# A change to a kernel

A Trainium2 kernel in Tile for eight cores. Each change is traced through the code before it is run; then its result is given, and at the end why.

## The inputs

From the reference program:

~~~python
D_MODEL = 1024
BATCH = 1
SEQ = 512
DEPTH = 1
DA_HEADS = 4
DA_QK_DIM = 64
DA_V_DIM = 2 * DA_QK_DIM
SB_HEADS = 8
SB_DIM = 64
DIL_PAIRS = ((128, 1), (512, 4), (2048, 16))
DIL_GROUPS = len(DIL_PAIRS)
DIL_HEADS_PER_GROUP = 4
DIL_HEADS = DIL_GROUPS * DIL_HEADS_PER_GROUP
DIL_DIM = 128
N_BRANCHES = 3
Q_BLOCK = 128
D_FF = 4 * D_MODEL
PLE_DIM = 256
REL_BUCKETS = 32
REL_MAX_DIST = 2048
BIAS_HEADS = DA_HEADS + DIL_HEADS
DEEPNORM_ALPHA = (2 * DEPTH) ** 0.25
DEEPNORM_BETA = (8 * DEPTH) ** -0.25
LN_EPS = 1e-5
RMS_EPS = 1e-5
IN_SIZES = (
    DA_HEADS * 2 * DA_QK_DIM, DA_HEADS * 2 * DA_QK_DIM, DA_HEADS * DA_V_DIM,
    SB_HEADS * SB_DIM, SB_HEADS * SB_DIM, SB_HEADS * SB_DIM,
    DIL_HEADS * DIL_DIM, DIL_HEADS * DIL_DIM, DIL_HEADS * DIL_DIM,
    N_BRANCHES * D_MODEL,
)
VALUE_SLOTS = (2, 5, 8)
IN_COLS = sum(IN_SIZES)
DA_OUT = DA_HEADS * DA_V_DIM
SB_OUT = SB_HEADS * SB_DIM
DIL_OUT = DIL_HEADS_PER_GROUP * DIL_DIM
def setup_float32(seed: int = 0) -> dict:
    key = jax.random.key(0)
    ks = jax.random.split(key, 20)
    f32 = jnp.float32
    nrm = lambda k, shape, s: jax.random.normal(k, shape, f32) * s
    col_scale = jnp.concatenate([jnp.full((s,), DEEPNORM_BETA if idx in VALUE_SLOTS else 1.0, f32)
                                 for idx, s in enumerate(IN_SIZES)])
    return {
        "x": nrm(ks[0], (BATCH, SEQ, D_MODEL), 1.0),
        "p": nrm(ks[1], (DEPTH, BATCH, SEQ, PLE_DIM), 1.0),
        "w_in": nrm(ks[2], (DEPTH, D_MODEL, IN_COLS), D_MODEL ** -0.5) * col_scale,
        "da_lambda": nrm(ks[3], (DEPTH, 4, DA_QK_DIM), 0.1),
        "da_norm": 1.0 + nrm(ks[4], (DEPTH, DA_V_DIM), 0.02),
        "w_branch_da": nrm(ks[5], (DEPTH, DA_OUT, D_MODEL), DA_OUT ** -0.5),
        "w_branch_sb": nrm(ks[6], (DEPTH, SB_OUT, D_MODEL), SB_OUT ** -0.5),
        "w_branch_dil": nrm(ks[7], (DEPTH, DIL_OUT, D_MODEL), DIL_OUT ** -0.5),
        "w_out": nrm(ks[8], (DEPTH, D_MODEL, D_MODEL), D_MODEL ** -0.5 * DEEPNORM_BETA),
        "ln1_g": 1.0 + nrm(ks[9], (DEPTH, D_MODEL), 0.02),
        "ln1_b": nrm(ks[10], (DEPTH, D_MODEL), 0.02),
        "w_up": nrm(ks[11], (DEPTH, D_MODEL, D_FF), D_MODEL ** -0.5),
        "w_down": nrm(ks[12], (DEPTH, D_FF, D_MODEL), D_FF ** -0.5 * DEEPNORM_BETA),
        "w_ple_gate": nrm(ks[13], (DEPTH, D_MODEL, D_MODEL), D_MODEL ** -0.5),
        "w_ple": nrm(ks[14], (DEPTH, PLE_DIM, D_MODEL), PLE_DIM ** -0.5 * DEEPNORM_BETA),
        "ln2_g": 1.0 + nrm(ks[15], (DEPTH, D_MODEL), 0.02),
        "ln2_b": nrm(ks[16], (DEPTH, D_MODEL), 0.02),
        "rel_bias": nrm(ks[17], (REL_BUCKETS, BIAS_HEADS), 0.3),
    }
def setup_float32(seed=0):
    import zlib
    import numpy as np
    out = dict(_drawn_inputs(seed))
    spreads = {}
    factors = {'da_lambda': 8.0,
     'da_norm': 22.946,
     'ln1_g': 2.783,
     'ln1_b': 2.817,
     'ln2_g': 8.232,
     'ln2_b': 8.189,
     'w_branch_dil': 3.966}
    for name, (base, spread) in spreads.items():
        noise = np.random.default_rng([zlib.crc32(name.encode()), seed]).standard_normal(out[name].shape)
        drawn = base * np.exp(spread * noise) if base else spread * noise
        out[name] = __import__('jax').numpy.asarray(drawn.astype(out[name].dtype))
    for name, factor in factors.items():
        out[name] = (out[name] * factor).astype(out[name].dtype)
    return out
def setup_inputs():
    return {k: jnp.asarray(v).astype(jnp.bfloat16) for k, v in setup_float32(0).items()}
~~~

## The kernel

This version passes the check below. Parts that the changes do not touch are left out, as marked.

~~~python
import math
import ml_dtypes
import numpy as np
import concourse.bass as bass
from concourse import mybir
BF = mybir.dt.bfloat16
F32 = mybir.dt.float32
ACT = mybir.ActivationFunctionType
ALU = mybir.AluOpType
AX = mybir.AxisListType
ALPHA = 2.0 ** 0.25
NEG = -30000.0
LN_EPS = 1e-5
RMS_EPS = 1e-5
LAM_INIT = 0.8 - 0.6 * math.exp(0.0)
def input_shard_spec():
    c8 = ("core_a", "core_b", "hbm")
    return {
        "p": (None, None, c8, None),
        "w_up": (None, None, c8),
        "w_down": (None, c8, None),
    }
def _bucket(d):
    d = np.maximum(d, 0)
    lr = np.log(np.maximum(d, 1).astype(np.float32) / np.float32(16)) / np.float32(math.log(2048 / 16))
    large = 16 + (lr.astype(np.float32) * np.float32(16)).astype(np.int32)
    return np.where(d < 16, d, np.minimum(large, 31))
def _onehot(dist, valid):
    n = len(dist)
    oh = np.zeros((33, n), np.float32)
    b = np.where(valid, _bucket(dist), 32)
    oh[b, np.arange(n)] = 1.0
    return oh
def _consts():
    i = np.arange(128)
    eye = np.eye(128)
    flip = eye[::-1]
    neg_l = np.where(i[:, None] >= i[None, :], -1.0, 0.0)
    neg_1 = -np.ones((128, 128))
    mask = np.where(i[:, None] >= i[None, :], NEG, 0.0)
    mean = np.full((128, 128), 1.0 / 1024)
    a_hi = float(ml_dtypes.bfloat16(ALPHA))
    a_lo = ALPHA - a_hi
    c = np.concatenate([eye, flip, neg_l, neg_1, mask, mean, eye * a_hi, eye * a_lo], axis=1).astype(ml_dtypes.bfloat16)
    pair = np.where((i[:, None] % 32) == (i[None, :] % 32), 0.25, 0.0).astype(np.float32)
    z = np.arange(770)
    d = 511 - z
    oh_da = _onehot(d, d >= 0)
    oh_g0 = _onehot(d, (d >= 0) & (d <= 128))
    oh_nat = np.stack([oh_da, oh_g0], axis=1).astype(ml_dtypes.bfloat16)
    z = np.arange(384)
    s = 255 - z
    oh_g1 = _onehot(2 * s, (s >= 0) & (s % 2 == 0))
    oh_g2 = _onehot(2 * s, (s >= 0) & (s % 8 == 0))
    oh_own = np.concatenate([oh_g1, oh_g2], axis=1).astype(ml_dtypes.bfloat16)
    return c, pair, oh_nat, oh_own
def kernel(tc, ins, outs):
    nc = tc.nc
# ... lines 59 to 67 left out
    with (
# ... lines 69 to 73 left out
        tc.tile_pool(name="dr", bufs=1, space=bass.MemoryType.DRAM) as dr,
    ):
        def bank(name, shape=(128, 512), dt=F32):
            return ps.tile(list(shape), dt, name=name, tag="pj")
        def small(name, shape=(128, 512), dt=F32):
            return ps1.tile(list(shape), dt, name=name, tag="sm")
        def wide(name):
            return ps2.tile([128, 512], F32, name=name + "a", tag="za"), ps2.tile([128, 1024], F32, name=name + "b", tag="zb")
        x_sb = sb.tile([128, 4, 1024], BF, name="x_sb", tag="B")
        cst = sb.tile([128, 8 * 128], BF, name="cst")
        eye, flip, neg_l, neg_1, maskn, meanm, eye_ah, eye_al = (cst[:, k * 128:(k + 1) * 128] for k in range(8))
        oho = sb.tile([33, 768], BF, name="oho")
        ohn = sb.tile([33, 2, 768], BF, name="ohn", tag="I")
        rbf = sb.tile([33, 16], BF, name="rbf")
        rb4 = sb.tile([33, 4, 4], BF, name="rb4")
        w_sb = sb.tile([128, 8, 3, 64], BF, name="w_sb", tag="H")
# ... lines 90 to 105 left out
        for s in range(3):
            sp.dma_start(out=w_sb[:, :, s], in_=wv[:, :, bass.ds(pid * 64 + (1536 + s * 512), 64)])
        sp.dma_start(out=ohn[:], in_=ohn_d[:, :, bass.ds(1 - par, 768)])
        sp.dma_start(out=cst[:, 128:], in_=c_d[:, 128:])
# ... lines 110 to 112 left out
        w_gt = sb.tile([128, 8, 384], BF, name="w_gt", tag="E")
        sp.dma_start(out=w_gt[:], in_=wv[:, :, bass.ds(pid * 384 + 7680, 384)])
        w_da = sb.tile([128, 3, 8, 128], BF, name="w_da", tag="D")
        for s in (1, 0, 2):
            sp.dma_start(out=w_da[:, s], in_=wv[:, :, bass.ds(head * 128 + s * 512, 128)])
        w_dl = sb.tile([128, 9, 8, 128], BF, name="w_dl", tag="A")
        def load_dl(s, g):
            sp.dma_start(out=w_dl[:, s * 3 + g], in_=wv[:, :, bass.ds(head * 128 + (3072 + s * 1536 + g * 512), 128)])
        load_dl(1, 0)
        load_dl(2, 0)
        lam_t = sb.tile([128, 4, 64], BF, name="lam_t")
        sp.dma_start(out=lam_t[:].rearrange("p a b -> p (a b)"), in_=ins["da_lambda"][0:1].rearrange("o a b -> o (a b)").to_broadcast([128, 256]))
        ng_t = sb.tile([128, 1], BF, name="ng_t")
# ... lines 126 to 129 left out
        xo = sb.tile([64, 1024], BF, name="xo")
        sp.dma_start(out=xo[:], in_=x_in[0][bass.ds(pid * 64, 64), :])
        p_t = sb.tile([64, 256], BF, name="p_t")
        sp.dma_start(out=p_t[:], in_=ins["p"][0, 0])
        ln1 = sb.tile([128, 2, 8], BF, name="ln1")
# ... lines 135 to 137 left out
        ln2 = sb.tile([128, 2, 256], BF, name="ln2")
# ... lines 139 to 141 left out
        pair = sb.tile([128, 128], F32, name="pair")
        sp.dma_start(out=pair[:], in_=pair_d[:, :])
        w_br = []
        w_o = sb.tile([128, 8, 1024], BF, name="w_o")
        wov = ins["w_out"][0].rearrange("(k p) n -> p k n", p=128)
        for nm in ("w_branch_sb", "w_branch_da", "w_branch_dil"):
            t_ = sb.tile([128, 4, 1024], BF, name=nm)
# ... lines 149 to 154 left out
        w_pl = sb.tile([128, 2, 1024], BF, name="w_pl")
        for k in range(2):
            sp.dma_start(out=w_pl[:, k], in_=ins["w_ple"][0].rearrange("(k p) n -> p k n", p=128)[:, k])
        w_u = sb.tile([128, 8, 512], BF, name="w_u", tag="B")
        for k in range(4):
            sp.dma_start(out=w_u[:, 2 * k:2 * k + 2], in_=ins["w_up"][0].rearrange("(k p) n -> p k n", p=128)[:, 2 * k:2 * k + 2])
        epsc = sb.tile([128, 2], F32, name="epsc")
        pool_e.memset(epsc[:, 0:1], RMS_EPS)
        pool_e.memset(epsc[:, 1:2], LN_EPS)
        sel = sb.tile([2, 2], F32, name="sel")
        sel_d = nc.inline_tensor(np.array([[-1.0, 0.0], [0.0, 1.0]], np.float32), name="c_sel")
        sp.dma_start(out=sel[:], in_=sel_d[:, :])
        onef = sb.tile([1, 1], F32, name="onef")
        pool_e.memset(onef[:], 1.0)
        sb_src = sb.tile([128, 8, 64], BF, name="sb_src")
        sb_rec = sb.tile([128, 8, 64], BF, name="sb_rec")
        da_src = sb.tile([128, 8, 32], BF, name="da_src")
        da_rec = sb.tile([128, 8, 32], BF, name="da_rec")
        dl_src = sb.tile([128, 8, 32], BF, name="dl_src")
        dl_rec = sb.tile([128, 8, 32], BF, name="dl_rec")
        g_src = sb.tile([128, 8, 3, 64], BF, name="g_src")
        g_rec = sb.tile([128, 8, 3, 64], BF, name="g_rec")
        x1_src = sb.tile([128, 8, 64], BF, name="x1_src")
        y_all = sb.tile([128, 2, 8, 4, 64], BF, name="y_all")
        st_src = sb.tile([2, 64], BF, name="st_src")
        st_all = sb.tile([128, 8, 64], BF, name="st_all")
        pool_e.memset(st_all[:], 0.0)
        ln1z = sb.tile([128, 8, 128], BF, name="ln1z")
        pool_e.memset(ln1z[:], 0.0)
        c_rec = sb.tile([128, 2, 8, 256], BF, name="c_rec")
        o_src = sb.tile([128, 2, 256], BF, name="o_src")
        o_all = sb.tile([128, 2, 8, 256], BF, name="o_all")
        with tc.collective(
            replica_groups=groups,
            shared_outs=[sb_rec[:], da_rec[:], dl_rec[:], g_rec[:], y_all[:], st_all[0:2], c_rec[:], o_all[:]],
            sems=17,
        ) as cc:
            def a2a(k, dst, src, pat):
                inc = cc.remote_dma_broadcast_einops(dst, src, remote_sem=cc.sems[k], rearrange=pat)
                cc.wait_inc(cc.sems[k], inc, acquire=[dst])
            def ag(k, dst, src, pat):
                inc = cc.remote_dma_broadcast_einops(dst, src, remote_sem=cc.sems[k], repeat=pat)
                cc.wait_inc(cc.sems[k], inc, acquire=[dst])
            def proj(dst, w, rhs):
                for k in range(8):
                    pe.matmul(dst, lhsT=w[:, k], rhs=rhs[:, k, :], start=(k == 0), stop=(k == 7))
            def projv(dst, xs, lo, w):
                for k in range(8):
                    pe.matmul(dst, lhsT=xs[:, k, lo:lo + 128], rhs=w[:, k, :], start=(k == 0), stop=(k == 7))
            with tc.manual_schedule():
                xT = sb.tile([128, 8, 512], BF, name="xT", tag="C")
                xw = sb.tile([128, 8, 256], BF, name="xw", tag="G")
                for t in range(4):
                    tp = bank(f"tp{t}", (128, 8, 128), BF)
                    for k in range(8):
                        pe.transpose(tp[:, k, :], x_sb[:, t, k * 128:(k + 1) * 128], eye)
                    dve.tensor_copy(xT[:, 0:4, t * 128:(t + 1) * 128], tp[:, 0:4, :])
                    act.copy(xT[:, 4:8, t * 128:(t + 1) * 128], tp[:, 4:8, :])
                    pool_e.tensor_copy(xw[:, :, t * 64:(t + 1) * 64], xT[:, :, bass.ds(ppar + t * 128, 64, step=2)])
                ln_s = sb.tile([4, 768], BF, name="ln_s", tag="F")
                for n, (lo, hi) in enumerate(((0, 384), (384, 768))):
                    lb = small(f"lb{n}")
                    srcs = [(0, ohn[:, 0, lo:hi]), (1, ohn[:, 1, lo:hi])]
                    if n == 0:
                        srcs += [(2, oho[:, 0:384]), (3, oho[:, 384:768])]
                    for q, (g, s_) in enumerate(srcs):
                        pe.matmul(lb[:4, 0:384], lhsT=rb4[:, g], rhs=s_, start=(q == 0), stop=(q == len(srcs) - 1))
                    dve.tensor_copy(ln_s[:, lo:hi], lb[:4, 0:384])
                ln_d = dr.tile([4, 768], BF, name="ln_d")
                pool_e.dma_start(out=ln_d[:], in_=ln_s[:])
                tda = sb.tile([128, 512], BF, name="tda")
                tdl = sb.tile([128, 896], BF, name="tdl")
                lt, l0 = ln_d[:].tensor, ln_d[:].offset
                pool_e.dma_start(out=tda[:], in_=bass.AP(lt, l0, [[2, 128], [1, 512]]))
                pool_e.dma_start(out=tdl[:, 0:384], in_=bass.AP(lt, l0 + 768 + 128, [[2, 128], [1, 384]]))
                pool_e.dma_start(out=tdl[:, 384:640], in_=bass.AP(lt, l0 + 2 * 768, [[1, 128], [1, 256]]))
                pool_e.dma_start(out=tdl[:, 640:896], in_=bass.AP(lt, l0 + 3 * 768, [[1, 128], [1, 256]]))
                lm = sb.tile([128, 2, 64], F32, name="lm")
                lam4 = lam_t[:].rearrange("p (a two) b -> p a two b", two=2)
                pool_e.tensor_tensor(lm[:], lam4[:, :, 0, :], lam4[:, :, 1, :], ALU.mult)
                sq = sb.tile([64, 512], BF, name="sq")
                sk = sb.tile([64, 512], BF, name="sk")
                sv = sb.tile([128, 4, 64], BF, name="sv")
                b_q = bank("sbqk")
                proj(b_q[:], w_sb[:, :, 0:2, :].rearrange("p k s f -> p k (s f)"), xT)
                act.mul(sq[:], b_q[0:64], 0.125)
                dve.tensor_copy(sk[:], b_q[64:128])
                b_v = bank("sbv", (128, 4, 64))
                for t in range(4):
                    projv(b_v[:, t, :], xT, t * 128, w_sb[:, :, 2])
                dve.tensor_copy(sv[:], b_v[:])
                def gate(j):
                    gp = bank(f"gp{j}")
                    proj(gp[:], w_gt[:, :, j * 128:(j + 1) * 128], xT)
                    return gp
                def gate_act(j, gp):
                    ge = wk.tile([128, 512], F32, name="ge", tag="f32w")
                    act.activation(ge[:], gp[:], ACT.Exp, scale=-1.0)
                    act.activation(ge[:], ge[:], ACT.Ln, bias=1.0)
                    act.activation(g_src[:, :, j, :], ge[:].rearrange("p (s f) -> p s f", s=8), ACT.Exp, scale=-1.0)
# ... lines 255 to 257 left out
                def zslice(o_, n):
                    return za[:, o_:o_ + n] if o_ < 512 else zb[:, o_ - 512:o_ - 512 + n]
                for i in (0, 1, 3, 2):
                    o_, w_ = zoff[i], 512 - 128 * i
                    pe.matmul(zslice(o_, w_), lhsT=sk[:, i * 128:(i + 1) * 128], rhs=sq[:, i * 128:], start=(i != 3), stop=False, skip_group_check=True)
                    pe.matmul(zslice(o_, 128), lhsT=eye, rhs=maskn, start=False, stop=False, skip_group_check=True)
                zm = sb.tile([128, 1280], F32, name="zm", tag="J")
                spb = sb.tile([128, 1280], BF, name="spb")
                parts = (slice(0, 512), slice(512, 1280))
                zp = (za[:, :], zb[:, 0:768])
                for sl, z_ in zip(parts, zp):
# ... lines 269 to 275 left out
                for i in range(4):
                    for j in range(i, 4):
                        w_ = 512 - 128 * j
                        o_ = zoff[i] + (j - i) * 128
                        pe.matmul(zslice(o_, w_), lhsT=(neg_l if j == i else neg_1), rhs=spb[:, zoff[j]:zoff[j] + w_], start=False, stop=True, skip_group_check=True)
                aT = sb.tile([128, 1280], BF, name="aT")
                for sl, z_ in zip(parts, zp):
# ... lines 283 to 285 left out
                dq = sb.tile([128, 256], BF, name="dq")
                dk = sb.tile([128, 2, 512], BF, name="dk")
                pool_e.memset(dk[64:128, 0], 0.0)
                pool_e.memset(dk[0:64, 1], 0.0)
                dv = sb.tile([128, 4, 128], BF, name="dv")
                b_k = bank("dak")
                proj(b_k[:], w_da[:, 1], xT)
                dve.tensor_copy(dk[0:64, 0], b_k[0:64])
                dve.tensor_copy(dk[64:128, 1], b_k[64:128])
                b_ = bank("daq")
                proj(b_[:, :256], w_da[:, 0], xw)
                dve.tensor_scalar_mul(dq[:], b_[:, :256], 0.125)
                b_ = bank("dav", (128, 4, 128))
                for t in range(4):
                    projv(b_[:, t, :], xT, t * 128, w_da[:, 2])
                dve.tensor_copy(dv[:], b_[:])
                so = small("so", (128, 4, 64))
                for t in range(4):
                    for i in range(t + 1):
                        lo = zoff[i] + (t - i) * 128
                        pe.matmul(so[:, t, :], lhsT=aT[:, lo:lo + 128], rhs=sv[:, i, :], start=(i == 0), stop=(i == t))
                so2 = sb.tile([128, 4, 2, 64], BF, name="so2")
                dve.tensor_copy(so2[:, :, 0, :], so[:])
                act.copy(so2[:, :, 1, :], so[:])
                da_a, da_b = wide("das")
                dview = {(0, 0): (0, 256), (0, 1): (256, 256), (1, 0): (512, 512), (1, 1): (1024, 512)}
                dsl = {}
                for (qt, m), (o_, w_) in dview.items():
                    d_ = dsl[qt, m] = da_a[:, o_:o_ + w_] if qt == 0 else da_b[:, o_ - 512:o_ - 512 + w_]
                    pe.matmul(d_, lhsT=flip, rhs=tda[:, 512 - w_:512], start=True, stop=False)
                    pe.matmul(d_, lhsT=dq[:, qt * 128:(qt + 1) * 128], rhs=dk[:, m, :w_], start=False, stop=True)
                dmx = sb.tile([128, 4], F32, name="dmx")
                dsum = sb.tile([128, 4], F32, name="dsum")
                dpr = sb.tile([128, 1536], BF, name="dpr", tag="J2")
                dve.reduce_max(dmx[:, 0:2], da_a[:].rearrange("p (m k) -> p m k", m=2), axis=AX.X, negate=True)
                dve.reduce_max(dmx[:, 2:4], da_b[:].rearrange("p (m k) -> p m k", m=2), axis=AX.X, negate=True)
                for n, (key, (o_, w_)) in enumerate(dview.items()):
                    act.activation(dpr[:, o_:o_ + w_], dsl[key], ACT.Exp, bias=dmx[:, n:n + 1], accum_out=dsum[:, n:n + 1])
                lms = sb.tile([128, 2], F32, name="lms")
                dve.reduce_sum(lms[:], lm[:], axis=AX.X)
                act.activation(lms[:], lms[:], ACT.Exp)
                nlam = sb.tile([128, 1], F32, name="nlam")
                dve.tensor_tensor(nlam[:], lms[:, 1:2], lms[:, 0:1], ALU.subtract)
                dve.tensor_scalar_add(nlam[:], nlam[:], -LAM_INIT)
                ng = sb.tile([128, 1], F32, name="ng")
                dve.tensor_scalar_mul(ng[:], ng_t[:], 1.0 - LAM_INIT)
                lq = sb.tile([128, 3, 256], BF, name="lq")
                lk0 = sb.tile([128, 512], BF, name="lk0")
                lk = sb.tile([128, 2, 256], BF, name="lk")
                lv0 = sb.tile([128, 4, 128], BF, name="lv0")
                lv = sb.tile([128, 2, 2, 128], BF, name="lv")
                LS = 128 ** -0.5
                b_ = bank("lk0")
                proj(b_[:], w_dl[:, 3], xT)
                dve.tensor_copy(lk0[:], b_[:])
# ... lines 341 to 345 left out
                ln1f = sb.tile([128, 8], F32, name="ln1f")
# ... lines 347 to 349 left out
                g1x = sb.tile([128, 2, 8, 64], BF, name="g1x", tag="I")
# ... lines 351 to 380 left out
                lmx = sb.tile([128, 2], F32, name="lmx")
                lsum = sb.tile([128, 2], F32, name="lsum")
                lpr = sb.tile([128, 1408], BF, name="lpr", tag="J")
                dpt = sb.tile([128, 12, 128], BF, name="dpt", tag="PT")
                def dapt(n0, nb):
                    tps = small(f"dpt{n0}", (128, nb, 128), BF)
                    for n in range(nb):
                        pe.transpose(tps[:, n, :], dpr[:, (n0 + n) * 128:(n0 + n + 1) * 128], eye)
                    return tps
                lspan = ((0, 512), (512, 1408))
                def dil_max(qt):
                    dve.reduce_max(lmx[:, qt:qt + 1], lsx[qt], axis=AX.X, negate=True)
                def dil_exp(qt):
                    a, b = lspan[qt]
                    act.activation(lpr[:, a:b], lsx[qt], ACT.Exp, bias=lmx[:, qt:qt + 1], accum_out=lsum[:, qt:qt + 1])
                r_ = sb.tile([128, 4], F32, name="r_")
                dve.reciprocal(r_[:], dsum[:])
                dve.tensor_scalar(r_[:, 1:4:2], r_[:, 1:4:2], nlam[:], None, ALU.mult)
                rl = sb.tile([128, 2], F32, name="rl")
# ... lines 400 to 413 left out
                for qt in range(2):
                    for m in range(2):
                        nb = 2 * (qt + 1)
                        n0 = (4 if qt else 0) + m * nb
                        for n in range(nb):
                            pe.matmul(dop[:, qt, m, :], lhsT=dpt[:, n0 + n, :], rhs=dv[:, n, :], start=(n == 0), stop=(n == nb - 1))
                t1 = sb.tile([128, 2, 128], F32, name="t1")
                of = sb.tile([128, 2, 128], F32, name="of")
                ss = sb.tile([128, 2], F32, name="ss")
                ob = sb.tile([128, 2, 128], BF, name="ob")
                def da_mix(qt):
                    dve.tensor_scalar(t1[:, qt], dop[:, qt, 1], r_[:, 2 * qt + 1:2 * qt + 2], None, ALU.mult)
                    dve.scalar_tensor_tensor(of[:, qt], dop[:, qt, 0], r_[:, 2 * qt:2 * qt + 1], t1[:, qt], ALU.mult, ALU.add)
                def da_sq(qt):
                    act.activation(t1[:, qt], of[:, qt], ACT.Square, accum_out=ss[:, qt:qt + 1])
                lpt = sb.tile([128, 11, 128], BF, name="lpt", tag="J2")
                def dilpt(n0, nb):
                    tps = small(f"lpt{n0}", (128, nb, 128), BF)
                    for n in range(nb):
                        pe.transpose(tps[:, n, :], lpr[:, (n0 + n) * 128:(n0 + n + 1) * 128], eye)
                    return tps
                tps = dilpt(0, 4)
                da_mix(0)
                act.copy(lpt[:, 0:4], tps[:])
                da_sq(0)
                mp = bank("mp", (128, 8, 64))
                for k in range(8):
                    pe.matmul(mp[:, k, :], lhsT=xo[:, k * 128:(k + 1) * 128], rhs=eye_ah[:64, :64], start=(k == 0), stop=False, skip_group_check=True)
                    pe.matmul(mp[:, k, :], lhsT=xo[:, k * 128:(k + 1) * 128], rhs=eye_al[:64, :64], start=False, stop=False, skip_group_check=True)
                tps = dilpt(4, 7)
                dve.tensor_copy(lpt[:, 4:8], tps[:, 0:4])
                act.copy(lpt[:, 8:11], tps[:, 4:7])
                da_mix(1)
                da_sq(1)
# ... lines 448 to 450 left out
                sbm = sb.tile([128, 4, 64], BF, name="sbm")
                rv = sb_rec[:].rearrange("p (k two) f -> p k two f", two=2)
                pool_e.tensor_copy(sbm[0:64], rv[0:64, :, 0, :])
                pool_e.tensor_copy(sbm[64:128], rv[64:128, :, 1, :])
                dar = da_rec[:].rearrange("p (h two) v -> p h v two", two=2)
                dlr = dl_rec[:].rearrange("p (h two) v -> p h v two", two=2)
                gv = g_rec[:].rearrange("p r j f -> p (r j) f")
                def branch(b, rhs_):
                    ep = bank(f"ep{b}", (128, 8, 64))
                    mg = sb.tile([128, 8, 64], BF, name=f"mg{b}")
                    gb = (1, 0, 2)[b] * 8
                    for j in range(8):
                        for k in range(4):
                            pe.matmul(ep[:, j, :], lhsT=w_br[b][:, k, j * 128:(j + 1) * 128], rhs=rhs_[:, k], start=(k == 0), stop=(k == 3))
                    return ep, mg, gb
                def merge(ep, mg, gb):
                    for hf in range(2):
                        hs = slice(hf * 4, hf * 4 + 4)
                        dve.tensor_tensor(mg[:, hs], ep[:, hs], gv[:, gb + hf * 4:gb + hf * 4 + 4], ALU.mult)
                    return mg
                def wout(mg, hf, last=False):
                    for j in range(8):
                        for k in range(hf * 4, hf * 4 + 4):
                            pe.matmul(mp[:, j, :], lhsT=w_o[:, k, j * 128:(j + 1) * 128], rhs=mg[:, k, :], start=False, stop=last and k == 7, skip_group_check=True)
                br0 = branch(0, sbm[:])
                vs = [lv0[:, 0], lv0[:, 1], lv[:, 0, 0], lv[:, 1, 0],
                      lv0[:, 1], lv0[:, 2], lv0[:, 3], lv[:, 0, 0], lv[:, 0, 1], lv[:, 1, 0], lv[:, 1, 1]]
                lo_ = small("lo", (128, 2, 128))
                for qt, (n0, nb) in enumerate(((0, 4), (4, 7))):
                    for n in range(nb):
                        pe.matmul(lo_[:, qt, :], lhsT=lpt[:, n0 + n, :], rhs=vs[n0 + n], start=(n == 0), stop=(n == nb - 1))
                obl = sb.tile([128, 2, 128], BF, name="obl")
                for qt in range(2):
                    dve.tensor_scalar(ob[:, qt], of[:, qt], ss[:, qt:qt + 1], None, ALU.mult)
                ot = small("dot", (128, 256), BF)
                for qt in range(2):
                    pe.transpose(ot[:, qt * 128:(qt + 1) * 128], ob[:, qt], eye)
                act.mul(da_src[:].rearrange("p a b -> p (a b)"), ot[:], ng[:])
                a2a(1, da_rec[:], da_src[:], "R p S f -> S p R f")
                mg0 = merge(*br0)
                for qt in range(2):
                    dve.tensor_scalar(obl[:, qt], lo_[:, qt], rl[:, qt:qt + 1], None, ALU.mult)
                wout(mg0, 0)
                ot = small("lot", (128, 256), BF)
                for qt in range(2):
                    pe.transpose(ot[:, qt * 128:(qt + 1) * 128], obl[:, qt], eye)
                dve.tensor_copy(dl_src[:].rearrange("p a b -> p (a b)"), ot[:])
                a2a(2, dl_rec[:], dl_src[:], "R p S f -> S p R f")
                wout(mg0, 1)
                w_us = sb.tile([128, 8, 512], BF, name="w_us", tag="C")
                for k in range(8):
                    act.mul(w_us[:, k], w_u[:, k], ln1f[:, k:k + 1])
                def pquarter(dst, lhs, rhs, n, t):
                    for k in range(n):
                        for qc in range(4):
                            pe.matmul(dst[qc * 32:(qc + 1) * 32, t * 256:(t + 1) * 256], lhsT=lhs[:, k, t * 32:(t + 1) * 32], rhs=rhs[:, k, qc * 256:(qc + 1) * 256],
                                      start=(k == 0 and t == 0), stop=(k == n - 1), skip_group_check=True)
                pT_p = small("pT_p", (128, 2, 64), BF)
                for k in range(2):
                    pe.transpose(pT_p[:, k, :], p_t[:, k * 128:(k + 1) * 128], eye[:64, :64])
                pT = sb.tile([128, 2, 64], BF, name="pT")
                dve.tensor_copy(pT[:], pT_p[:])
                br1 = branch(1, dar)
                mg1 = merge(*br1)
                pw_p = small("pw_p")
                pquarter(pw_p, pT, w_pl, 2, 0)
                pquarter(pw_p, pT, w_pl, 2, 1)
                wout(mg1, 0)
                br2 = branch(2, dlr)
                mg2 = merge(*br2)
                wout(mg1, 1)
                pw = sb.tile([128, 512], BF, name="pw", tag="H")
                dve.tensor_copy(pw[:], pw_p[:])
                wout(mg2, 0)
                wout(mg2, 1, True)
                y3 = sb.tile([128, 3, 8, 64], BF, name="y3", tag="F2")
                y1, dd, dsq = (y3[:, q] for q in range(3))
                dve.tensor_copy(y1[:, 0:4], mp[:, 0:4])
                act.copy(y1[:, 4:8], mp[:, 4:8])
                for hf in range(2):
                    hs = slice(hf * 4, hf * 4 + 4)
                    ag(4 + hf, y_all[:, hf].rearrange("p r k f -> p r (k f)"), y1[:, hs].rearrange("p k f -> p (k f)"), "R p f -> S p R f")
                uv_p = small("uv_p")
                def uvmm(ks):
                    for k in ks:
                        pe.matmul(uv_p[:], lhsT=ln1z[:, k], rhs=w_u[:, k, :], start=(k == 0), stop=(k == 7))
                uvmm(range(0, 2))
                oza, ozb = wide("oz")
                mu_p = oza[:, 0:64]
                va_p = ozb[:, 0:64]
                for k in range(8):
                    pe.matmul(mu_p, lhsT=meanm, rhs=y1[:, k, :], start=(k == 0), stop=(k == 7))
                for hf in range(2):
                    hs = slice(hf * 4, hf * 4 + 4)
                    dve.tensor_tensor(dd[:, hs], y1[:, hs], mu_p.unsqueeze(1).to_broadcast([128, 4, 64]), ALU.subtract)
                    act.activation(dsq[:, hs], dd[:, hs], ACT.Square)
                uvmm(range(2, 6))
                for k in range(8):
                    pe.matmul(va_p, lhsT=meanm, rhs=dsq[:, k, :], start=(k == 0), stop=(k == 7))
                lnv = sb.tile([128, 64], F32, name="lnv")
                act.activation(lnv[:], va_p, ACT.Ln, bias=epsc[:, 1:2])
                sg2 = sb.tile([2, 64], F32, name="sg2")
                act.activation(sg2[:], lnv[0:2], ACT.Exp, scale=0.5)
                rsb = sb.tile([128, 64], BF, name="rsb")
                act.activation(rsb[:], lnv[:], ACT.Exp, scale=-0.5)
                rs2 = sb.tile([1, 64], F32, name="rs2")
                act.activation(rs2[:], lnv[0:1], ACT.Exp, scale=-1.0)
                dve.tensor_scalar(sg2[:], sg2[:], sel[:, 1:2], None, ALU.mult)
                dve.scalar_tensor_tensor(st_src[:], mu_p[0:2], sel[:, 0:1], sg2[:], ALU.mult, ALU.add)
                ag(6, st_all[0:2], st_src[:], "R p f -> S p R f")
                uvmm(range(6, 8))
                uv = sb.tile([128, 512], BF, name="uv")
                act.copy(uv[:], uv_p[:])
                for hf in range(2):
                    hs = slice(hf * 4, hf * 4 + 4)
                    dve.tensor_tensor(dd[:, hs], dd[:, hs], g1x[:, 0, hs], ALU.mult)
                    dve.tensor_tensor(dd[:, hs], dd[:, hs], rsb[:].unsqueeze(1).to_broadcast([128, 4, 64]), ALU.mult)
                    dve.tensor_tensor(x1_src[:, hs], dd[:, hs], g1x[:, 1, hs], ALU.add)
                w_pg = sb.tile([128, 8, 1024], BF, name="w_pg", tag="A")
                pool_e.tensor_copy(w_pg[0:1, :, 0:1], st_all[0:1, :, 0:1])
                wpgv = ins["w_ple_gate"][0].rearrange("(k p) n -> p k n", p=128)
                w_d = sb.tile([128, 4, 1024], BF, name="w_d")
# ... lines 573 to 577 left out
                hid = sb.tile([128, 4, 512], BF, name="hid", tag="D")
                hps = {}
                def up_half(j, hf):
                    if hf == 0:
                        hps[j] = bank(f"hp{j}", (128, 4, 8, 16))
                    for k in range(hf * 4, hf * 4 + 4):
                        pe.matmul(hps[j][:], lhsT=w_us[:, k, j * 128:(j + 1) * 128],
                                  rhs=y_all[:, k // 4, :, k % 4, :].rearrange("p r (b i) -> p b r i", b=4), start=(k == 0), stop=False)
                def up_end(j):
                    hp = hps[j]
                    pe.matmul(hp[:], lhsT=uv[:, j * 128:(j + 1) * 128], rhs=st_all[:].rearrange("p r (b i) -> p b r i", b=4), start=False, stop=True)
                    hpf = hp[:].rearrange("p b r i -> p (b r i)")
                    for hf in range(1 if j < 3 else 2):
                        cs = slice(0, 512) if j < 3 else slice(hf * 256, hf * 256 + 256)
                        hr = wk.tile([128, 512], BF, name="hr", tag="bfw")
                        act.activation(hr[:, cs], hpf[:, cs], ACT.Relu)
                        dve.tensor_tensor(hid[:, j, cs], hr[:, cs], hr[:, cs], ALU.mult)
                for j in range(2):
                    up_half(j, 0)
# ... lines 597 to 603 left out
                c_all = sb.tile([128, 8, 2, 256], BF, name="c_all", tag="B")
                y2 = sb.tile([128, 2, 256], F32, name="y2", tag="G")
                bn = sb.tile([128, 2, 6], F32, name="bn")
                mv = sb.tile([128, 2, 2], F32, name="mv")
                st = sb.tile([128, 2, 2], F32, name="st")
                sgf = sb.tile([128, 2, 256], F32, name="sgf", tag="E")
                sgb = sb.tile([128, 2, 256], BF, name="sgb")
                base = sb.tile([128, 2, 256], F32, name="base", tag="PT")
# ... lines 612 to 615 left out
                rq = sb.tile([128, 2], F32, name="rq")
                dve.tensor_copy(rq[:], rq_p)
                cpa, cpb = wide("cp")
                cps = (cpa[:, 0:256], cpb[:, 0:256])
                pp = small("pp")
                bp = small("bp")
                abp = wk.tile([128, 512], F32, name="abp", tag="f32w")
                def resid():
                    for t in range(2):
                        for k in range(8):
                            qc, kk = k // 2, k % 2
                            pe.matmul(bp[qc * 32:(qc + 1) * 32, t * 256 + kk * 128:t * 256 + (kk + 1) * 128], lhsT=x1_src[:, k, t * 32:(t + 1) * 32], rhs=eye, start=True, stop=True, skip_group_check=True)
                    act.mul(abp[:], bp[:], ALPHA)
                def ple_mm(t):
                    pquarter(pp, x1_src, w_pg, 8, t)
                def ple(t):
                    ts_ = slice(t * 256, (t + 1) * 256)
                    sg = sgf[:, t]
                    act.activation(sg, pp[:, ts_], ACT.Exp, scale=-1.0)
                    act.activation(sg, sg, ACT.Ln, bias=1.0)
                    act.activation(sgb[:, t], sg, ACT.Exp, scale=-1.0)
                    dve.tensor_tensor(sgb[:, t], sgb[:, t], pw[:, ts_], ALU.mult)
                    dve.tensor_tensor(base[:, t], sgb[:, t], abp[:, ts_], ALU.add)
                def down(t, qc):
                    fp = bank(f"fp{t}{qc}", (128, 2, 256))
                    for b, k in (((0, 0), (1, 0), (0, 1), (1, 1), (0, 2), (1, 2), (0, 3), (1, 3)) if t == qc == 0 else [(b, k) for b in range(2) for k in range(4)]):
                            bb = t * 2 + b
                            first = b == 0 and k == 0 if t == qc == 0 else k == 0
                            pe.matmul(fp[:, b, :], lhsT=hid[:, k, bb * 128:(bb + 1) * 128], rhs=w_d[:, k, qc * 256:(qc + 1) * 256], start=first, stop=(k == 3), skip_group_check=True)
                    n = t * 4 + qc
                    src = c_all[:, n]
                    if n == 7:
                        act.copy(src[:, 0], fp[:, 0])
                        dve.tensor_copy(src[:, 1], fp[:, 1])
                    elif n % 2 == 0:
                        act.copy(src, fp[:])
                    else:
                        dve.tensor_copy(src, fp[:])
                    a2a(7 + n, c_rec[qc * 32:(qc + 1) * 32, t], src, "R (S i) b f -> S (b i) R f")
                vv = sb.tile([128, 2], F32, name="vv")
                def reduce_half(t):
                    cq = cps[t]
                    for r in range(8):
                        pe.matmul(cq, lhsT=eye, rhs=c_rec[:, t, r, :], start=(r == 0), stop=(r == 7))
                    dve.scalar_tensor_tensor(y2[:, t], cq, rq[:, t:t + 1], base[:, t], ALU.mult, ALU.add)
                    dve.bn_stats(bn[:, t], y2[:, t])
                    dve.bn_aggr(mv[:, t], bn[:, t])
                    dve.scalar_tensor_tensor(mv[:, t, 1:2], mv[:, t, 0:1], mv[:, t, 0:1], mv[:, t, 1:2], ALU.mult, ALU.add)
                def norm_mm(t):
                    sp_p = cpb[:, 512 + 4 * t:514 + 4 * t]
                    pe.matmul(sp_p, lhsT=pair[:], rhs=mv[:, t], start=True, stop=True)
                def norm_half(t):
                    dve.tensor_copy(st[:, t], cpb[:, 512 + 4 * t:514 + 4 * t])
                    dve.scalar_tensor_tensor(vv[:, t:t + 1], st[:, t, 0:1], st[:, t, 0:1], st[:, t, 1:2], ALU.mult, ALU.subtract)
                    act.activation(vv[:, t:t + 1], vv[:, t:t + 1], ACT.Ln, bias=epsc[:, 1:2], scale=-1.0)
                    act.activation(vv[:, t:t + 1], vv[:, t:t + 1], ACT.Exp, scale=-0.5)
                    dve.scalar_tensor_tensor(y2[:, t], y2[:, t], st[:, t, 0:1], ln2[:, 0], ALU.subtract, ALU.mult)
                    dve.scalar_tensor_tensor(o_src[:, t], y2[:, t], vv[:, t:t + 1], ln2[:, 1], ALU.mult, ALU.add)
                def send_half(t):
                    ag(15 + t, o_all[:, t], o_src[:, t], "R p f -> S p R f")
                def store_half(t):
                    ov = out[0].rearrange("(r t2 tok) (q c) -> t2 q tok r c", r=8, t2=2, q=4)
                    for qc in range(4):
                        (sp if qc % 2 == 0 or t == 0 else act).dma_start(out=ov[t, qc], in_=o_all[qc * 32:(qc + 1) * 32, t])
                for qc in range(4):
                    down(0, qc)
                resid()
                ple_mm(0)
                ple(0)
                down(1, 0)
                down(1, 1)
                reduce_half(0)
                down(1, 2)
                down(1, 3)
                norm_mm(0)
                norm_half(0)
                send_half(0)
                store_half(0)
                ple_mm(1)
                ple(1)
                reduce_half(1)
                norm_mm(1)
                norm_half(1)
# ... lines 699 to 701 left out
~~~

## The check

Each version is built for the chip and then run in the instruction-level simulator with its race detector on. The run must end, and the outputs must be finite and agree with the reference within bounds. A version can fail by a data race, a semaphore race, a deadlock, NaN or inf, wrong values, a read of memory that it has not written, or a refusal by the build. The simulator fills memory that was never written with NaN and refuses most reads of bytes that still belong to an earlier tile. Tile gives a tile its slot at its first write; tiles of one tag take their slots in the order in which the code first writes them, while other ready work may be reordered; a deadlock over slots is found when the kernel is built. The race detector takes semaphore waits and drains, with what follows from them, as order. Queue order serves between TensorE's matmuls and transposes, except in the row-tile case below; on another engine it does not order a compute instruction's write after an earlier compute instruction's read, whatever the distance. It also counts as data races, when nothing orders them, two engines on one PSUM bank and 32-partition quadrant, reads included; two matmuls from different row tiles of one tiling mode into one bank and quadrant; and two Pool instructions in which different Q7 cores both read or both write the same 16 partitions, the cores being counted from each operand's start partition. A wait on an engine's compute instruction covers its earlier compute instructions. Most reads of SBUF or PSUM bytes last written under another tensor's name are refused, padding included.

## Change 1, to the kernel above

~~~diff
--- before.py
+++ after.py
@@ -187,7 +187,7 @@
         with tc.collective(
             replica_groups=groups,
             shared_outs=[sb_rec[:], da_rec[:], dl_rec[:], g_rec[:], y_all[:], st_all[0:2], c_rec[:], o_all[:]],
-            sems=17,
+            sems=18,
         ) as cc:
             def a2a(k, dst, src, pat):
                 inc = cc.remote_dma_broadcast_einops(dst, src, remote_sem=cc.sems[k], rearrange=pat)
@@ -202,6 +202,11 @@
                 for k in range(8):
                     pe.matmul(dst, lhsT=xs[:, k, lo:lo + 128], rhs=w[:, k, :], start=(k == 0), stop=(k == 7))
             with tc.manual_schedule():
+                wz = sb.tile([128, 512], BF, name="wz", tag="F2")
+                dve.memset(wz[:], 0.0)
+                wp = small("wp")
+                for k in range(6):
+                    pe.matmul(wp[:], lhsT=wz[:, 0:128], rhs=wz[:], start=(k == 0), stop=(k == 5))
                 xT = sb.tile([128, 8, 512], BF, name="xT", tag="C")
                 xw = sb.tile([128, 8, 256], BF, name="xw", tag="G")
                 for t in range(4):
@@ -211,6 +216,17 @@
                     dve.tensor_copy(xT[:, 0:4, t * 128:(t + 1) * 128], tp[:, 0:4, :])
                     act.copy(xT[:, 4:8, t * 128:(t + 1) * 128], tp[:, 4:8, :])
                     pool_e.tensor_copy(xw[:, :, t * 64:(t + 1) * 64], xT[:, :, bass.ds(ppar + t * 128, 64, step=2)])
+                sq = sb.tile([64, 512], BF, name="sq")
+                sk = sb.tile([64, 512], BF, name="sk")
+                sv = sb.tile([128, 4, 64], BF, name="sv")
+                b_q = bank("sbqk")
+                proj(b_q[:], w_sb[:, :, 0:2, :].rearrange("p k s f -> p k (s f)"), xT)
+                act.mul(sq[:], b_q[0:64], 0.125)
+                dve.tensor_copy(sk[:], b_q[64:128])
+                b_v = bank("sbv", (128, 4, 64))
+                for t in range(4):
+                    projv(b_v[:, t, :], xT, t * 128, w_sb[:, :, 2])
+                dve.tensor_copy(sv[:], b_v[:])
                 ln_s = sb.tile([4, 768], BF, name="ln_s", tag="F")
                 for n, (lo, hi) in enumerate(((0, 384), (384, 768))):
                     lb = small(f"lb{n}")
@@ -232,17 +248,6 @@
                 lm = sb.tile([128, 2, 64], F32, name="lm")
                 lam4 = lam_t[:].rearrange("p (a two) b -> p a two b", two=2)
                 pool_e.tensor_tensor(lm[:], lam4[:, :, 0, :], lam4[:, :, 1, :], ALU.mult)
-                sq = sb.tile([64, 512], BF, name="sq")
-                sk = sb.tile([64, 512], BF, name="sk")
-                sv = sb.tile([128, 4, 64], BF, name="sv")
-                b_q = bank("sbqk")
-                proj(b_q[:], w_sb[:, :, 0:2, :].rearrange("p k s f -> p k (s f)"), xT)
-                act.mul(sq[:], b_q[0:64], 0.125)
-                dve.tensor_copy(sk[:], b_q[64:128])
-                b_v = bank("sbv", (128, 4, 64))
-                for t in range(4):
-                    projv(b_v[:, t, :], xT, t * 128, w_sb[:, :, 2])
-                dve.tensor_copy(sv[:], b_v[:])
                 def gate(j):
                     gp = bank(f"gp{j}")
                     proj(gp[:], w_gt[:, :, j * 128:(j + 1) * 128], xT)
@@ -505,24 +510,31 @@
                         for qc in range(4):
                             pe.matmul(dst[qc * 32:(qc + 1) * 32, t * 256:(t + 1) * 256], lhsT=lhs[:, k, t * 32:(t + 1) * 32], rhs=rhs[:, k, qc * 256:(qc + 1) * 256],
                                       start=(k == 0 and t == 0), stop=(k == n - 1), skip_group_check=True)
+                uv_p = small("uv_p")
+                def uvmm(ks):
+                    for k in ks:
+                        pe.matmul(uv_p[:], lhsT=ln1z[:, k], rhs=w_u[:, k, :], start=(k == 0), stop=(k == 7))
                 pT_p = small("pT_p", (128, 2, 64), BF)
                 for k in range(2):
                     pe.transpose(pT_p[:, k, :], p_t[:, k * 128:(k + 1) * 128], eye[:64, :64])
                 pT = sb.tile([128, 2, 64], BF, name="pT")
                 dve.tensor_copy(pT[:], pT_p[:])
-                br1 = branch(1, dar)
-                mg1 = merge(*br1)
+                uvmm(range(0, 2))
                 pw_p = small("pw_p")
                 pquarter(pw_p, pT, w_pl, 2, 0)
                 pquarter(pw_p, pT, w_pl, 2, 1)
-                wout(mg1, 0)
+                br1 = branch(1, dar)
+                mg1 = merge(*br1)
                 br2 = branch(2, dlr)
-                mg2 = merge(*br2)
-                wout(mg1, 1)
-                pw = sb.tile([128, 512], BF, name="pw", tag="H")
-                dve.tensor_copy(pw[:], pw_p[:])
+                mg2 = br2[1]
+                for hf in range(2):
+                    hs = slice(hf * 4, hf * 4 + 4)
+                    dve.tensor_tensor(mg2[:, hs], br2[0][:, hs], gv[:, br2[2] + hf * 4:br2[2] + hf * 4 + 4], ALU.mult)
+                    dve.tensor_tensor(mg2[:, hs], mg2[:, hs], mg1[:, hs], ALU.add)
+                uvmm(range(2, 3))
                 wout(mg2, 0)
                 wout(mg2, 1, True)
+                pw = sb.tile([128, 512], BF, name="pw", tag="H")
                 y3 = sb.tile([128, 3, 8, 64], BF, name="y3", tag="F2")
                 y1, dd, dsq = (y3[:, q] for q in range(3))
                 dve.tensor_copy(y1[:, 0:4], mp[:, 0:4])
@@ -530,11 +542,7 @@
                 for hf in range(2):
                     hs = slice(hf * 4, hf * 4 + 4)
                     ag(4 + hf, y_all[:, hf].rearrange("p r k f -> p r (k f)"), y1[:, hs].rearrange("p k f -> p (k f)"), "R p f -> S p R f")
-                uv_p = small("uv_p")
-                def uvmm(ks):
-                    for k in ks:
-                        pe.matmul(uv_p[:], lhsT=ln1z[:, k], rhs=w_u[:, k, :], start=(k == 0), stop=(k == 7))
-                uvmm(range(0, 2))
+                act.copy(pw[:], pw_p[:])
                 oza, ozb = wide("oz")
                 mu_p = oza[:, 0:64]
                 va_p = ozb[:, 0:64]
@@ -544,7 +552,7 @@
                     hs = slice(hf * 4, hf * 4 + 4)
                     dve.tensor_tensor(dd[:, hs], y1[:, hs], mu_p.unsqueeze(1).to_broadcast([128, 4, 64]), ALU.subtract)
                     act.activation(dsq[:, hs], dd[:, hs], ACT.Square)
-                uvmm(range(2, 6))
+                uvmm(range(3, 6))
                 for k in range(8):
                     pe.matmul(va_p, lhsT=meanm, rhs=dsq[:, k, :], start=(k == 0), stop=(k == 7))
                 lnv = sb.tile([128, 64], F32, name="lnv")
@@ -657,10 +665,8 @@
                     cq = cps[t]
                     for r in range(8):
                         pe.matmul(cq, lhsT=eye, rhs=c_rec[:, t, r, :], start=(r == 0), stop=(r == 7))
-                    dve.scalar_tensor_tensor(y2[:, t], cq, rq[:, t:t + 1], base[:, t], ALU.mult, ALU.add)
-                    dve.bn_stats(bn[:, t], y2[:, t])
-                    dve.bn_aggr(mv[:, t], bn[:, t])
-                    dve.scalar_tensor_tensor(mv[:, t, 1:2], mv[:, t, 0:1], mv[:, t, 0:1], mv[:, t, 1:2], ALU.mult, ALU.add)
+                    dve.scalar_tensor_tensor(y2[:, t], cq, rq[:, t:t + 1], base[:, t], ALU.mult, ALU.add, accum_out=mv[:, t, 0:1])
+                    act.activation(sgf[:, t], y2[:, t], ACT.Square, accum_out=mv[:, t, 1:2])
                 def norm_mm(t):
                     sp_p = cpb[:, 512 + 4 * t:514 + 4 * t]
                     pe.matmul(sp_p, lhsT=pair[:], rhs=mv[:, t], start=True, stop=True)
@@ -672,7 +678,11 @@
                     dve.scalar_tensor_tensor(y2[:, t], y2[:, t], st[:, t, 0:1], ln2[:, 0], ALU.subtract, ALU.mult)
                     dve.scalar_tensor_tensor(o_src[:, t], y2[:, t], vv[:, t:t + 1], ln2[:, 1], ALU.mult, ALU.add)
                 def send_half(t):
-                    ag(15 + t, o_all[:, t], o_src[:, t], "R p f -> S p R f")
+                    if t == 0:
+                        ag(15, o_all[:, 0], o_src[:, 0], "R p f -> S p R f")
+                    else:
+                        for h in range(2):
+                            ag(16 + h, o_all[h * 64:(h + 1) * 64, 1], o_src[h * 64:(h + 1) * 64, 1], "R p f -> S p R f")
                 def store_half(t):
                     ov = out[0].rearrange("(r t2 tok) (q c) -> t2 q tok r c", r=8, t2=2, q=4)
                     for qc in range(4):
@@ -686,9 +696,9 @@
                 down(1, 1)
                 reduce_half(0)
                 down(1, 2)
-                down(1, 3)
                 norm_mm(0)
                 norm_half(0)
+                down(1, 3)
                 send_half(0)
                 store_half(0)
                 ple_mm(1)
~~~

### Trace

1. Hunks in order.
 - `sems=17` becomes 18.
 - `wz` (tag "F2", 1024 bytes per partition), a memset and six matmuls into `wp` (tag "sm") are added.
 - The `sq`/`sk`/`sv` block moves ahead of `ln_s`.
 - `uv_p`/`uvmm` move ahead of `pT_p`. The quarter matmuls precede branch 1. `mg1` and `mg2` are summed before a single `wout`. The `pw` copy goes to ScalarE after the two `ag` calls.
 - `uvmm` ranges become 0-2, 2-3, 3-6, 6-8.
 - `reduce_half` drops `bn_stats`/`bn_aggr` for two `accum_out` writes into `mv`.
 - `send_half(1)` is split over semaphores 16 and 17.
 - `down(1, 3)` moves after `norm_half(0)`.

2. Semaphores. `a2a` uses 1 and 2 in print and `7 + n` for n = 0..7, that is 7..14. `ag` uses 4, 5, 6, 15, then 16 and 17. The highest index is 17, and `sems=18` admits 0..17. Each of 16 and 17 has one broadcast and one wait whose `inc` comes from that call. The halves are partitions 0-63 and 64-127 of `o_all[:, 1]`, disjoint, and each wait acquires its own half. The final calls lie in left-out lines 699-701, but the split covers the whole former range. No shared increment appears.

3. Warm-up. `dve.memset(wz[:], 0.0)` writes all 128x512 before the matmuls read `wz[:, 0:128]` and `wz[:]`. Each output is [128, 512] fp32, one bank exactly, with start at k = 0 and stop at k = 5. Nothing reads `wp`, so its release depends on the matmuls alone. `y3` (3·8·64·2 = 3072 bytes) shares "F2" and is first written long after, so `wz` is already finished. The tag's slot is sized to the larger tile. Nothing fails here.

4. Does the moved `sq`/`sk`/`sv` block read anything early? It reads `xT`, written in the loop just above, and `w_sb`, loaded by DMA near the top. `sq` comes from `b_q[0:64]` on ScalarE and `sk` from `b_q[64:128]` on VectorE: quadrants 0-1 against 2-3, so no bank collision, and the two lines are unaltered. The `lb` banks come later and need nothing that the block holds.

5. Slots of "sm". First writes now run `pT_p`, `uv_p` (through `uvmm(range(0, 2))`), `pw_p`. `uv_p` lives until `act.copy(uv[:], uv_p[:])`; `pw_p` until `act.copy(pw[:], pw_p[:])`. With two slots: `pT_p` takes one, `uv_p` the other, and `pw_p` takes the slot of `pT_p` once `dve.tensor_copy(pT[:], pT_p[:])` has run. With one slot, `pw_p` would wait for `uv_p`, whose last matmuls are issued after the quarter matmuls on the same queue: a cycle. The `ps1` pool's size is in left-out lines 69-73, so it cannot be settled from print. Eight banks less three for `wide` leave five for "pj" and "sm", so two slots fit.

6. `uv_p` accumulation: k = 0,1, then 2, then 3,4,5, then 6,7. Each index occurs once, start at 0, stop at 7. Interposed groups write other tiles' banks, so their starts do not clear the bits of `uv_p`. The PSUM page limits that clearing to the bank being written. Complete.

7. Merge arithmetic. `merge(*br1)` yields mg1 = ep1·gate. Then mg2 = ep2·gate, and `mg2 + mg1` in bf16. `wout(mg2, 0)` and `wout(mg2, 1, True)` cover k = 0..3 and 4..7, giving `mp` the sum of both products by linearity. The first half of `mg1` is written before it is added. `mp` still receives `mg0` separately. Only one extra bf16 rounding is added. `pw` is written by its ScalarE copy before `ple` reads it.

8. `reduce_half`, in numbers. Formerly `bn_stats` and `bn_aggr` over the 256 columns of `y2[:, t]` left mv[...,0] = mean and mv[...,1] = variance, and the next line turned the latter into mean² + var = E[y²]. Now `accum_out=mv[:, t, 0:1]` holds Σy over 256 values, and the Square's `accum_out=mv[:, t, 1:2]` holds Σy². The ScalarE tables page describes its accumulator as adding the results along the free dimension, and nothing divides.
 Is the factor 1/256 put elsewhere? The consumer is `pe.matmul(sp_p, lhsT=pair[:], rhs=mv[:, t]...)`, with `pair = np.where(..., 0.25, 0.0)`. Four quarter-rows i, i+32, i+64, i+96 are averaged at 0.25, right for means and not for sums. The diff leaves `pair` alone, and the Square has no scale. So st0 = 256·mean and st1 = 256·E[y²].

9. Following the value through `norm_half`: `vv = st0·st0 - st1`, then `Ln` with `scale=-1.0`, bias LN_EPS. The argument is 256·E[y²] − 65536·mean² + 1e-5. It is negative once |mean| exceeds about rms/16. The size of the mean decides between finite wrong values and NaN.

10. Estimate. `x1` has spread about 2.78 from the `ln1_g` factor, so the up projection has variance about 7.8. The relu² second moment is 1.5·7.8² = 91, root 9.5. `w_down` has deviation 4096^-0.5·0.595, giving a down spread of about 5.7. Adding 1.19·2.78 = 3.3 in quadrature gives rms about 6.6. The threshold is 6.6/16 = 0.41. The mean over 1024 columns of the down part has deviation 5.7/32 = 0.18; the normalised part adds little. The threshold sits near 2.3 deviations, about 2 percent of 512 tokens, roughly ten. For those, Ln takes a negative argument. The Trainium skill does not say what Ln returns there; mathematically it is undefined, so NaN is expected, and it passes through Exp into `vv` and `o_src`. The remaining tokens get y − 256·mean scaled by about 1/(16·rms), also wrong.

11. Remaining places. `sgf[:, t]` as scratch: its former content was consumed by `sgb` in `ple(t)`, which precedes each `reduce_half(t)`; it is fp32 [128, 256] like `y2`. Moving `norm_mm(0)` before `down(1, 3)` reads only `mv[:, 0]`, already produced; its output columns 512-513 lie in the second bank of `cpb`, away from `cpb[:, 0:256]`. The later sends keep their own semaphores.

12. Weighing. The missing 1/256 is certain on every schedule and spoils all rows. The unseen size of "sm" is possible trouble only, and print gives no sign of it. With some ten rows expected below zero, the first visible failure should be NaN from the logarithm, and finite wrong values are the alternative should no mean reach the threshold.

Verdict before the run: it produces NaN or inf (chance of passing: 4 in 100).

### Result

The version produced NaN or inf.

~~~text
concourse.bass_interp.WorkerFailure: Worker process crashed during simulation: 3 (exit code 1), 4 (exit code 1), 7 (exit code 1), 8 (exit code 1)
Worker 3 raised bass_rust.NonfiniteError: dt.float32@vv_1248_set:[[2, 128], [1, 1]]_acted has 4 nan elements, 3.125%
(The other workers' errors are in this exception's `raised`, and on stderr.)
~~~

## Trying a fix

Steps 8 and 9 found it. Worker 3's 4 NaNs of 128 (3.125%) in one column of `vv` fit one token's four quarter rows after the first `Ln`. The missing 1/256 is supplied at the copy into `st`, which feeds every later use; `pair` may have readers in left-out lines.

~~~diff
--- before.py
+++ after.py
@@ -672,5 +672,5 @@
                     pe.matmul(sp_p, lhsT=pair[:], rhs=mv[:, t], start=True, stop=True)
                 def norm_half(t):
-                    dve.tensor_copy(st[:, t], cpb[:, 512 + 4 * t:514 + 4 * t])
+                    dve.tensor_scalar_mul(st[:, t], cpb[:, 512 + 4 * t:514 + 4 * t], 1.0 / 256)
                     dve.scalar_tensor_tensor(vv[:, t:t + 1], st[:, t, 0:1], st[:, t, 0:1], st[:, t, 1:2], ALU.mult, ALU.subtract)
                     act.activation(vv[:, t:t + 1], vv[:, t:t + 1], ACT.Ln, bias=epsc[:, 1:2], scale=-1.0)
~~~

`st` again holds the mean and E[y²], so the `Ln` argument is variance plus 1e-5, positive, and the subtraction uses the true mean. The scale is an exact power of two; engine, operands and instruction count stay as they were. The remaining risk is a second fault behind the NaN: the split sends on 16 and 17, the size of "sm" in left-out lines, or the bounds. The build already passed, so slots are settled. Chance of passing: 88 in 100.

The patched version passed the check.

The pass confirms that the repaired `st` gives finite outputs within the bounds and that no second fault showed behind the NaN; the patched version was not run on a chip. It cures the fault and gives up neither order nor a part of the change. That `pair` may have other readers is a guess at left-out lines. The forecast lists the size of "sm" as a risk, yet calls "slots are settled"; the latter holds. Scaling `pair` itself would mend the printed use too, provided that no left-out line reads `pair` for something else.

## Why change 1 failed

The rule comes from the code: whatever averages the quarter-rows must itself hold, or be followed or preceded by, every divisor that its inputs no longer carry. The skill's activation-tables page says that the accumulator output adds along the free dim, and the passing repair implies the same of the VectorE one. Before the change, `bn_stats` and `bn_aggr` supplied the 1/256.

A chip would be harmed too: the same code makes every row's mean and variance wrong there, whatever its Ln returns for a negative argument.

The trace in hindsight. Step 8 decided it, and step 9 gave the sign. Recounted: 65536/256 = 256, root 16; 6.6/16 = 0.41; 5.7/32 = 0.18; 1.5·7.8² = 91. All agree.

Step 5 left the "sm" slot count open and guessed "two slots fit"; the simulation started, so no slot cycle stopped the build. Step 2 relied on left-out lines for the last sends, and the patched version passes with that split. Step 10's "roughly ten" tokens remains an estimate: the message details worker 3 alone and not the three other workers. Step 10 expected NaN from the logarithm, and the run agrees.

To carry over. When a mean-and-variance instruction is replaced by accumulator sums, follow the missing divisor to the matrix or scale that consumes them, then work out the sign of what reaches the logarithm.
